# RMS-norm cross-partition sum of squares moved from one fp32 matmul to two fp32r matmuls on a split operand

A Trainium2 kernel in raw Bass, reviewed for correctness before it was run.

## The reference

~~~python
import math
import jax, jax.numpy as jnp
from jax import lax
import numpy as np
D_MODEL = 1024
BATCH = 1
SEQ = 512
DEPTH = 2
N_A_LAYERS = DEPTH // 2
N_B_LAYERS = DEPTH - N_A_LAYERS
CONV_WIDTH = 31
FOX_HEADS = 16
FOX_HEAD_DIM = D_MODEL // FOX_HEADS
MEM_LEN = 256
MEM_HEADS = 4
MEM_HEAD_DIM = D_MODEL // MEM_HEADS
D_FF = 4 * D_MODEL
Q_BLOCK = 128
RMS_EPS = 1e-6
LN_EPS = 1e-5
def rmsnorm(x, g):
    xf = x.astype(jnp.float32)
    y = xf * lax.rsqrt(jnp.mean(xf * xf, axis=-1, keepdims=True) + RMS_EPS)
    return (y * g.astype(jnp.float32)).astype(x.dtype)
def layernorm(x, g, b):
    xf = x.astype(jnp.float32)
    mu = jnp.mean(xf, axis=-1, keepdims=True)
    var = jnp.mean(jnp.square(xf - mu), axis=-1, keepdims=True)
    y = (xf - mu) * lax.rsqrt(var + LN_EPS)
    return (y * g.astype(jnp.float32) + b.astype(jnp.float32)).astype(x.dtype)
def conformer_conv(h, w_pw1, b_pw1, w_dw, b_dw, ln_g, ln_b, w_pw2, b_pw2):
    u = h @ w_pw1 + b_pw1
    a, gate = jnp.split(u, 2, axis=-1)
    u = a * jax.nn.sigmoid(gate)
    u = lax.conv_general_dilated(
        u, w_dw[:, None, :].astype(u.dtype),
        window_strides=(1,), padding=[(CONV_WIDTH - 1, 0)],
        dimension_numbers=("NWC", "WIO", "NWC"),
        feature_group_count=D_MODEL) + b_dw
    u = jax.nn.silu(layernorm(u, ln_g, ln_b))
    return u @ w_pw2 + b_pw2
def fox_attention(h, w_q, w_o, k, v, c_bhs):
    B, S, _ = h.shape
    nb = S // Q_BLOCK
    q = (h @ w_q).reshape(B, nb, Q_BLOCK, FOX_HEADS, FOX_HEAD_DIM).transpose(1, 0, 2, 3, 4)
    c_q = c_bhs.reshape(B, FOX_HEADS, nb, Q_BLOCK).transpose(2, 0, 1, 3)
    key_pos = jnp.arange(S)
    scale = 1.0 / math.sqrt(FOX_HEAD_DIM)
    def block(args):
        qi, ci, i = args
        s = jnp.einsum("bqhd,bkhd->bhqk", qi, k).astype(jnp.float32) * scale
        s = s + (ci[..., :, None] - c_bhs[:, :, None, :])
        q_pos = i * Q_BLOCK + jnp.arange(Q_BLOCK)
        mask = key_pos[None, :] <= q_pos[:, None]
        s = jnp.where(mask[None, None], s, -jnp.inf)
        p = jax.nn.softmax(s, axis=-1)
        return jnp.einsum("bhqk,bkhd->bqhd", p.astype(v.dtype), v)
    out = lax.map(block, (q, c_q, jnp.arange(nb)))
    out = out.transpose(1, 0, 2, 3, 4).reshape(B, S, D_MODEL)
    return out @ w_o
def memory_cross_attention(h, mem_n, w_q, w_k, w_v, w_o):
    B, S, _ = h.shape
    q = (h @ w_q).reshape(B, S, MEM_HEADS, MEM_HEAD_DIM)
    k = (mem_n @ w_k).reshape(B, MEM_LEN, MEM_HEADS, MEM_HEAD_DIM)
    v = (mem_n @ w_v).reshape(B, MEM_LEN, MEM_HEADS, MEM_HEAD_DIM)
    s = jnp.einsum("bshd,bmhd->bhsm", q, k).astype(jnp.float32) / math.sqrt(MEM_HEAD_DIM)
    p = jax.nn.softmax(s, axis=-1)
    o = jnp.einsum("bhsm,bmhd->bshd", p.astype(v.dtype), v).reshape(B, S, D_MODEL)
    return o @ w_o
def sqrelu_mlp(h, w1, w2):
    return jnp.square(jax.nn.relu(h @ w1)) @ w2
def first_inputs(seed: int = 0) -> dict:
    key = jax.random.key(seed)
    ks = iter(jax.random.split(key, 40))
    def nrm(shape, scale):
        return jax.random.normal(next(ks), shape, jnp.float32) * scale
    def gain(shape):
        return 1.0 + nrm(shape, 0.05)
    D = D_MODEL
    return {
        "x": nrm((BATCH, SEQ, D), 1.0),
        "mem": nrm((BATCH, MEM_LEN, D), 1.0),
        "norm_mix_g": gain((DEPTH, D)),
        "norm_mem_g": gain((DEPTH, D)),
        "norm_memsrc_g": gain((DEPTH, D)),
        "norm_ff_g": gain((DEPTH, D)),
        "mem_wq": nrm((DEPTH, D, D), D ** -0.5),
        "mem_wk": nrm((DEPTH, D, D), D ** -0.5),
        "mem_wv": nrm((DEPTH, D, D), D ** -0.5),
        "mem_wo": nrm((DEPTH, D, D), 0.5 * D ** -0.5),
        "ff_w1": nrm((DEPTH, D, D_FF), D ** -0.5),
        "ff_w2": nrm((DEPTH, D_FF, D), 0.5 * D_FF ** -0.5),
        "conv_pw1_w": nrm((N_A_LAYERS, D, 2 * D), D ** -0.5),
        "conv_pw1_b": nrm((N_A_LAYERS, 2 * D), 0.02),
        "conv_dw_w": nrm((N_A_LAYERS, CONV_WIDTH, D), CONV_WIDTH ** -0.5),
        "conv_dw_b": nrm((N_A_LAYERS, D), 0.02),
        "conv_ln_g": gain((N_A_LAYERS, D)),
        "conv_ln_b": nrm((N_A_LAYERS, D), 0.02),
        "conv_pw2_w": nrm((N_A_LAYERS, D, D), 0.5 * D ** -0.5),
        "conv_pw2_b": nrm((N_A_LAYERS, D), 0.02),
        "kv_norm_g": gain((D,)),
        "kvf_w": nrm((D, 2 * D + FOX_HEADS), D ** -0.5),
        "fgate_b": 3.0 + nrm((FOX_HEADS,), 0.5),
        "fox_wq": nrm((N_B_LAYERS, D, D), D ** -0.5),
        "fox_wo": nrm((N_B_LAYERS, D, D), 0.5 * D ** -0.5),
        "final_norm_g": gain((D,)),
    }
def first_block(x, mem, norm_mix_g, norm_mem_g, norm_memsrc_g, norm_ff_g,
              mem_wq, mem_wk, mem_wv, mem_wo, ff_w1, ff_w2,
              conv_pw1_w, conv_pw1_b, conv_dw_w, conv_dw_b, conv_ln_g, conv_ln_b,
              conv_pw2_w, conv_pw2_b,
              kv_norm_g, kvf_w, fgate_b, fox_wq, fox_wo, final_norm_g):
    B, S, D = x.shape
    k = v = c_bhs = None
    for l in range(DEPTH):
        if l == N_A_LAYERS:
            hk = rmsnorm(x, kv_norm_g)
            kvf = hk @ kvf_w
            k = kvf[..., :D].reshape(B, S, FOX_HEADS, FOX_HEAD_DIM)
            v = kvf[..., D:2 * D].reshape(B, S, FOX_HEADS, FOX_HEAD_DIM)
            log_f = jax.nn.log_sigmoid((kvf[..., 2 * D:] + fgate_b).astype(jnp.float32))
            c_bhs = jnp.cumsum(log_f, axis=1).transpose(0, 2, 1)
        h = rmsnorm(x, norm_mix_g[l])
        if l < N_A_LAYERS:
            a = l
            x = x + conformer_conv(h, conv_pw1_w[a], conv_pw1_b[a], conv_dw_w[a], conv_dw_b[a],
                                   conv_ln_g[a], conv_ln_b[a], conv_pw2_w[a], conv_pw2_b[a])
        else:
            bl = l - N_A_LAYERS
            x = x + fox_attention(h, fox_wq[bl], fox_wo[bl], k, v, c_bhs)
        h = rmsnorm(x, norm_mem_g[l])
        mem_n = rmsnorm(mem, norm_memsrc_g[l])
        x = x + memory_cross_attention(h, mem_n, mem_wq[l], mem_wk[l], mem_wv[l], mem_wo[l])
        h = rmsnorm(x, norm_ff_g[l])
        x = x + sqrelu_mlp(h, ff_w1[l], ff_w2[l])
    return rmsnorm(x, final_norm_g)
N_MIXERS = 2
N_HEADS = 16
HEAD_DIM = D_MODEL // N_HEADS
CONV_WIDTH_2 = 3
BRANCHES = ((128, 1), (512, 4), (2048, 16))
NUM_BUCKETS = 32
MAX_DISTANCE = 2048
D_FF_2 = ((8 * D_MODEL // 3 + 255) // 256) * 256
EPS = 1e-6
NEG_INF = -1e30
def rms_norm(x, g):
    xf = x.astype(jnp.float32)
    y = xf * lax.rsqrt(jnp.mean(xf * xf, axis=-1, keepdims=True) + EPS)
    return (y * g.astype(jnp.float32)).astype(x.dtype)
def t5_bucket(dist):
    exact = NUM_BUCKETS // 2
    df = jnp.maximum(dist, 1).astype(jnp.float32)
    large = exact + (jnp.log(df / exact) / math.log(MAX_DISTANCE / exact)
                     * (NUM_BUCKETS - exact)).astype(jnp.int32)
    large = jnp.minimum(large, NUM_BUCKETS - 1)
    return jnp.where(dist < exact, dist, large)
def short_conv_mixer(h, w_in, conv_k, w_out):
    b, c, u = jnp.split(h @ w_in, 3, axis=-1)
    y = lax.conv_general_dilated(
        c * u, conv_k[:, None, :].astype(u.dtype),
        window_strides=(1,), padding=[(CONV_WIDTH_2 - 1, 0)],
        dimension_numbers=("NWC", "WIO", "NWC"),
        feature_group_count=D_MODEL)
    return (b * y) @ w_out
def dilated_branch(q, k, v, rel_bias, window, dilation):
    bsz, seq, nh, dh = q.shape
    blk = window // dilation
    L = seq // dilation
    nb = -(-L // blk)
    Lp = nb * blk
    def sub(t):
        t = t.reshape(bsz, L, dilation, nh, dh).transpose(0, 2, 1, 3, 4)
        t = jnp.pad(t, ((0, 0), (0, 0), (0, Lp - L), (0, 0), (0, 0)))
        return t.reshape(bsz, dilation, nb, blk, nh, dh)
    def with_prev(t):
        prev = jnp.pad(t, ((0, 0), (0, 0), (1, 0), (0, 0), (0, 0), (0, 0)))[:, :, :-1]
        return jnp.concatenate([prev, t], axis=3)
    qb = sub(q)
    kk = with_prev(sub(k))
    vv = with_prev(sub(v))
    s = jnp.einsum("brnqhd,brnkhd->brnhqk", qb, kk,
                   preferred_element_type=jnp.float32) * (HEAD_DIM ** -0.5)
    qi = jnp.arange(blk)[:, None]
    ki = jnp.arange(2 * blk)[None, :]
    rel = qi + blk - ki
    band = (rel >= 0) & (rel <= blk)
    valid_start = (jnp.arange(nb)[:, None, None] > 0) | (ki >= blk)[None]
    mask = band[None] & valid_start
    bias = rel_bias[t5_bucket(jnp.clip(rel, 0) * dilation)]
    s = s + bias.transpose(2, 0, 1).astype(jnp.float32)
    s = jnp.where(mask[:, None], s, NEG_INF)
    lse = jax.nn.logsumexp(s, axis=-1)
    p = jnp.exp(s - lse[..., None])
    o = jnp.einsum("brnhqk,brnkhd->brnqhd", p.astype(v.dtype), vv,
                   preferred_element_type=jnp.float32)
    o = o.reshape(bsz, dilation, Lp, nh, dh)[:, :, :L]
    o = o.transpose(0, 2, 1, 3, 4).reshape(bsz, seq, nh, dh)
    lse = lse.transpose(0, 1, 2, 4, 3).reshape(bsz, dilation, Lp, nh)[:, :, :L]
    lse = lse.transpose(0, 2, 1, 3).reshape(bsz, seq, nh)
    return o, lse
def dilated_attention_mixer(h, w_qkv, w_out, rel_bias):
    bsz, seq, _ = h.shape
    qkv = (h @ w_qkv).reshape(bsz, seq, 3, N_HEADS, HEAD_DIM)
    q, k, v = qkv[:, :, 0], qkv[:, :, 1], qkv[:, :, 2]
    outs, lses = [], []
    for window, dilation in BRANCHES:
        o, l = dilated_branch(q, k, v, rel_bias, window, dilation)
        outs.append(o)
        lses.append(l)
    alpha = jax.nn.softmax(jnp.stack(lses, axis=0), axis=0)
    o = jnp.sum(alpha[..., None] * jnp.stack(outs, axis=0), axis=0)
    return o.reshape(bsz, seq, D_MODEL).astype(h.dtype) @ w_out
def swiglu(h, w_gate, w_up, w_down):
    return (jax.nn.silu(h @ w_gate) * (h @ w_up)) @ w_down
def second_inputs(seed: int = 0) -> dict:
    key = jax.random.key(seed)
    ks = jax.random.split(key, 14)
    n_conv = (DEPTH + 1) // 2
    n_attn = DEPTH // 2
    f32 = jnp.float32
    nrm = lambda k, shape, scale: jax.random.normal(k, shape, f32) * scale
    return {
        "x": nrm(ks[0], (BATCH, SEQ, D_MODEL), 1.0),
        "mix_norm": 1.0 + nrm(ks[1], (DEPTH, D_MODEL), 0.05),
        "ffn_norm": 1.0 + nrm(ks[2], (DEPTH, D_MODEL), 0.05),
        "final_norm": 1.0 + nrm(ks[3], (D_MODEL,), 0.05),
        "conv_w_in": nrm(ks[4], (n_conv, D_MODEL, 3 * D_MODEL), D_MODEL ** -0.5),
        "conv_kernel": nrm(ks[5], (n_conv, CONV_WIDTH_2, D_MODEL), CONV_WIDTH_2 ** -0.5),
        "conv_w_out": nrm(ks[6], (n_conv, D_MODEL, D_MODEL), D_MODEL ** -0.5),
        "attn_w_qkv": nrm(ks[7], (n_attn, D_MODEL, 3 * D_MODEL), D_MODEL ** -0.5),
        "attn_w_out": nrm(ks[8], (n_attn, D_MODEL, D_MODEL), D_MODEL ** -0.5),
        "rel_bias": nrm(ks[9], (NUM_BUCKETS, N_HEADS), 0.2),
        "ffn_w_gate": nrm(ks[10], (DEPTH, D_MODEL, D_FF_2), D_MODEL ** -0.5),
        "ffn_w_up": nrm(ks[11], (DEPTH, D_MODEL, D_FF_2), D_MODEL ** -0.5),
        "ffn_w_down": nrm(ks[12], (DEPTH, D_FF_2, D_MODEL), D_FF_2 ** -0.5),
    }
def second_block(x, mix_norm, ffn_norm, final_norm, conv_w_in, conv_kernel, conv_w_out,
              attn_w_qkv, attn_w_out, rel_bias, ffn_w_gate, ffn_w_up, ffn_w_down):
    for i in range(DEPTH):
        h = rms_norm(x, mix_norm[i])
        j = i // N_MIXERS
        if i % N_MIXERS == 0:
            x = x + short_conv_mixer(h, conv_w_in[j], conv_kernel[j], conv_w_out[j])
        else:
            x = x + dilated_attention_mixer(h, attn_w_qkv[j], attn_w_out[j], rel_bias)
        h = rms_norm(x, ffn_norm[i])
        x = x + swiglu(h, ffn_w_gate[i], ffn_w_up[i], ffn_w_down[i])
    return rms_norm(x, final_norm)
def setup_inputs(seed=0):
    out = dict(first_inputs(seed))
    for name, value in second_inputs(seed + 1).items():
        if name != "x":
            out[name + "_2"] = value
    return out
def reference(
    x, mem, norm_mix_g, norm_mem_g, norm_memsrc_g, norm_ff_g, mem_wq, mem_wk, mem_wv, mem_wo,
    ff_w1, ff_w2, conv_pw1_w, conv_pw1_b, conv_dw_w, conv_dw_b, conv_ln_g, conv_ln_b,
    conv_pw2_w, conv_pw2_b, kv_norm_g, kvf_w, fgate_b, fox_wq, fox_wo, final_norm_g, mix_norm_2,
    ffn_norm_2, final_norm_2, conv_w_in_2, conv_kernel_2, conv_w_out_2, attn_w_qkv_2,
    attn_w_out_2, rel_bias_2, ffn_w_gate_2, ffn_w_up_2, ffn_w_down_2,
):
    x = first_block(
        x, mem, norm_mix_g, norm_mem_g, norm_memsrc_g, norm_ff_g, mem_wq, mem_wk, mem_wv,
        mem_wo, ff_w1, ff_w2, conv_pw1_w, conv_pw1_b, conv_dw_w, conv_dw_b, conv_ln_g,
        conv_ln_b, conv_pw2_w, conv_pw2_b, kv_norm_g, kvf_w, fgate_b, fox_wq, fox_wo,
        final_norm_g,
    )
    return second_block(
        x, mix_norm_2, ffn_norm_2, final_norm_2, conv_w_in_2, conv_kernel_2, conv_w_out_2,
        attn_w_qkv_2, attn_w_out_2, rel_bias_2, ffn_w_gate_2, ffn_w_up_2, ffn_w_down_2,
    )
_drawn_inputs = setup_inputs
def setup_inputs(seed=0):
    import zlib
    import numpy as np
    out = dict(_drawn_inputs(seed))
    spreads = {}
    factors = {'norm_mem_g': 8.0,
     'norm_memsrc_g': 6.78,
     'conv_pw1_b': 4.607,
     'conv_ln_b': 5.295,
     'kv_norm_g': 3.771,
     'rel_bias_2': 3.053}
    for name, (base, spread) in spreads.items():
        noise = np.random.default_rng([zlib.crc32(name.encode()), seed]).standard_normal(out[name].shape)
        drawn = base * np.exp(spread * noise) if base else spread * noise
        out[name] = __import__('jax').numpy.asarray(drawn.astype(out[name].dtype))
    for name, factor in factors.items():
        out[name] = (out[name] * factor).astype(out[name].dtype)
    return out
~~~

## The kernel before

This version passed the check below.

Parts that the change does not touch are left out, as marked.

~~~python
from contextlib import ExitStack, contextmanager
import numpy as np
import concourse.bass as bass
from concourse import mybir
P = 128
F32 = mybir.dt.float32
F32R = mybir.dt.float32r
ALU = mybir.AluOpType
ACT = mybir.ActivationFunctionType
AX_X = mybir.AxisListType.X
D = 1024
S = 512
DC = D // P
TB = S // P
MEM = 256
MB = MEM // P
D_FF = 4 * D
D_FF2 = 2816
TAPS = 31
PAD = TAPS - 1
DVE_PAIRS = 3
CONV_PE = dict(psum_read=2)
ACC = 0
UNIT_A, UNIT_B, UNIT_C = 2, 4, 6
TURN_UNIT = (UNIT_C, UNIT_A)
MEAN, VARIANCE = ACC, ACC + 1
KV = dict(tiles=4, part_hi=2, part_lo=2)
ROUNDS = [(0, 5), (5, 5), (10, 5), (15, 4), (19, 4), (23, 4), (27, 4)]
HEADS, HEAD_DIM = 16, 64
MEM_HEADS, MEM_HEAD_DIM = 4, 256
BUCKETS, MAX_DISTANCE = 32, 2048
BRANCHES = ((128, 1), (512, 4), (2048, 16))
RMS_EPS, LN_EPS = 1e-6, 1e-5
MASKED = -2.0 ** 100
EVEN, ODD = 0, 1
PAIRS = HEADS // 2
SCORED = (0, 2, 3, 1)
SHIFTED = ((EVEN, 0), (ODD, 3), (EVEN, 3), (ODD, 2), (ODD, 0), (EVEN, 2), (ODD, 1), (EVEN, 1))
EXPD = ((EVEN, 0), (ODD, 3), (ODD, 2), (ODD, 0), (EVEN, 3), (ODD, 1), (EVEN, 1), (EVEN, 2))
SUMMED = ((ODD, 2), (ODD, 0), (EVEN, 0), (EVEN, 2))
NORMED = ((ODD, 2), (ODD, 3), (ODD, 0), (ODD, 1), (EVEN, 1), (EVEN, 2), (EVEN, 3), (EVEN, 0))
TURNED = ((ODD, 1), (ODD, 0), (EVEN, 1), (EVEN, 0))
TURNED_KEYS = ((0,), (1, 3, 2))
TURNED_COLS = ((0, 512), (512, 1280))
WO_AHEAD = 2
SLOTS = 4
COLS = 512
GCOLS = 640
SBUF_BASE = 16640
GROUP = {
    "relu2": dict(psum_read=2, t_ready=2, part_hi=2, part_lo=2),
    "gate": dict(psum_read=2, gated=1, t_ready=1, part_hi=1, part_lo=1),
    "glu": dict(psum_read=2, gated=1, t_ready=1),
    "glu_split": dict(psum_read=2, gated=1, t_ready=1, part_hi=1, part_lo=1),
    "cu": dict(psum_read=2, step=4),
    "bmul": dict(psum_read=2, t_ready=2, part_hi=2, part_lo=2),
    "proj": dict(psum_read=2, part_hi=2, part_lo=2),
    "add": dict(psum_read=2),
}
STATS = dict(pe_side=1, act_side=1, rstd_ready=1)
MEM_ROWS = dict(act_side=3, step=3)
MEM_TURN = dict(pe_side=2, part_hi=2, part_lo=2)
PARTIAL_SUMS = (1, 2, 2)
LN_CENTRED = dict(pe_side=1, step=7, squared=4)
LN_SUM = dict(pe_side=1, act_side=1)
LN_SCALED = dict(rstd_ready=1, step=4, gated=4, part_hi=4, part_lo=4)
GATES_SPLIT = dict(act_side=1, step=2)
GATES = dict(pe_side=1, psum_read=2)
GATES_SUM = dict(act_side=3, step=3)
COLUMNS = dict(pe_side=1, step=1)
TWO_NORMS = dict(pe_side=2, act_side=2, rstd_ready=5)
PROLOGUE = dict(pe_side=1, step=1)
TURN_X = dict(pe_side=1)
FIRST_LO = dict(taken=2, part_lo=1)
ROWS = dict(pe_side=2, step=3)
WARM, WARM_BETWEEN = 6, 2
def prep_counts(first, n, split=True, squares=True, last=False, twice=False):
    c = {}
    if split:
# ... lines 80 to 87 left out
VECTORS = {}
# ... lines 89 to 99 left out
def distance_tables():
# ... lines 101 to 114 left out
    return onehot, np.tile(logcount[None, :], (HEADS, 1))
class Book:
# ... lines 117 to 129 left out
    def loop(self, n, per):
# ... lines 131 to 140 left out
        self.index, self.per = None, {}
def banks_of(b, units):
    return [4 * b.parity + n if units is None else units[n // 2] + n % 2 for n in range(4)]
def group_counts(kind, tiles, columns=False, reprep=None, **_):
    c = {**GROUP[kind], "tiles": tiles}
    if columns:
# ... lines 147 to 161 left out
        return c
    c = {k: TB * n for k in ("scored", "shifted", "expd", "normed")}
    c.update({k: 2 * n for k in ("summed", "turned", "turned_hi", "turned_lo")})
    c.update({k: PAIRS for k in ("out_hi", "out_lo")})
    c.update(weighed=n, tables=n // 4)
    return c
def schedule(b, e):
    step, psum_read, t_ready, part_lo = "step", "psum_read", "t_ready", "part_lo"
    def do(step, counts, *args, **kw):
        if step in e:
            e[step](*args, **kw)
        b.add(**counts)
    def groups(kind, src, rhs, dst=None, first=False, tiles=4, g=0, n=1, c0=None, **kw):
        for i in range(n):
            do("group", group_counts(kind, tiles, **kw), kind, src, g + i, rhs, dst, first and i == 0, tiles,
               at=(g if c0 is None else c0) + i, **kw)
            b.parity ^= 1
    def normed(kind, src, rhs, dst=None, n=1, **kw):
        do("group", {**group_counts(kind, 4), **STATS}, kind, src, 0, rhs, dst, True, 4, at=0, stats=True, **kw)
        b.parity ^= 1
        groups(kind, src, rhs, dst, n=n - 1, g=1, **kw)
    def add(src, rhs, gain=None, tiles=4, fresh=True, bias=None, row0=0, split=True,
            last=False, twice=None, after=None, since=0):
        for g in range(2):
            if after == "fox" and g:
                do("keys_back", {})
            do("group", group_counts("add", tiles), "add", src, g, rhs, None, fresh and g == 0, tiles,
               at=g, bias=bias, row0=row0, after=after if g == 0 else None, since=since,
               behind=after if g else None,
               free=((psum_read, -2), (part_lo, -2)) if since and g else None)
            b.parity ^= 1
            if gain is not None:
                do("prep", prep_counts(2 * g, 2, split, last=last, twice=twice is not None), gain, 2 * g, 2, split,
                   last=last, twice=twice)
    def keys(layer, g, unit, **kw):
        do("kv", KV, f"mem_wk{layer}", g, "km", unit, **kw)
    def values(layer, g, unit, **kw):
        do("kv", KV, f"mem_wv{layer}", g, "vm", unit, **kw)
    def mem_attention(layer, next_gain):
# ... lines 201 to 204 left out
    def ff(layer, next_gain, twice=None):
# ... lines 206 to 218 left out
        add(down, "mid", gain=next_gain, row0=(rounds - 1) * D, twice=twice)
    def swiglu(layer, next_gain, last=False):
        src, down = f"glu2{layer}", f"down2{layer}"
        normed("gate", src, "h", "mid", n=4)
# ... lines 223 to 228 left out
    def gain(name, layer=0):
        return VECTORS[name] + DC * layer
    def glu(g, gate, value, kind="glu", **kw):
        do("group", group_counts(kind, 4), kind, "pw1", g, "h", None, False, 4, at=g, units=(gate, value), **kw)
    pair_taps = [(p, k) for p in range(DVE_PAIRS) for k in range(TAPS)]
# ... lines 234 to 342 left out
def build_in(nc, A, out, ctx):
    def sem(name):
        return ctx.enter_context(nc.semaphore(name))
    KB = 1024
    place = [SBUF_BASE]
    def region(nbytes):
        place[0] += nbytes
        assert place[0] <= nc.sbuf_usable_end
        return place[0] - nbytes
    def at(name, shape, dt, offset):
        return nc.alloc_sbuf_tensor_at(name, shape, dt, offset=offset)
    rows, n_rows = vector_rows()
    R_X, R_H, R_MID = region(16 * KB), region(32 * KB), region(32 * KB)
    R_ST, R_W = region(16 * KB), region(32 * KB)
    R_A0, R_A1, R_T = region(32 * KB), region(32 * KB), region(8 * KB)
    x = at("x", [P, DC, S], F32, R_X)
    h_hi, h_lo = at("h_hi", [P, DC, S], F32R, R_H), at("h_lo", [P, DC, S], F32R, R_H + 16 * KB)
    mid_hi, mid_lo = at("mid_hi", [P, DC, S], F32R, R_MID), at("mid_lo", [P, DC, S], F32R, R_MID + 16 * KB)
    stage = at("stage", [P, SLOTS, 2, COLS], F32, R_ST)
    w_hi = at("w_hi", [P, SLOTS, 2, COLS], F32R, R_W)
    w_lo = at("w_lo", [P, SLOTS, 2, COLS], F32R, R_W + 16 * KB)
    q_hi, q_lo = at("q_hi", [P, DC, S], F32R, R_A0), at("q_lo", [P, DC, S], F32R, R_A0 + 16 * KB)
    k_hi, k_lo = at("k_hi", [P, DC, S], F32R, R_A1), at("k_lo", [P, DC, S], F32R, R_A1 + 16 * KB)
    t = at("t", [P, 4, S], F32, R_T)
    R_ACC = region(2 * KB)
    rstd, acc = at("rstd", [P, S], F32, region(2 * KB)), at("acc", [P, S], F32, R_ACC)
    ident, ones = at("ident", [P, P], F32, region(512)), at("ones", [P, P], F32, region(512))
    mask = at("mask", [P, P], F32, region(512))
    vec = at("vec", [P, n_rows], F32, region((n_rows * 4 + 31) // 32 * 32))
    small = at("small", [P, 64], F32, region(256))
    xnat = at("xnat", [P, TB, D], F32, R_MID)
    vrow = at("vrow", [P, 4, P], F32, R_A0)
    g_tab = at("g_tab", [HEADS, GCOLS], F32, R_A1)
    g_log = at("g_log", [HEADS, GCOLS], F32, R_A1 + 3 * KB)
    onehot_sb = at("onehot_sb", [BUCKETS, GCOLS], F32, R_A1 + 6 * KB)
    relb = at("relb", [BUCKETS, HEADS], F32, R_A1 + 9 * KB)
    memn = at("memn", [P, MB, D], F32, R_A0 + 8 * KB)
    junk = at("junk", [P, D], F32, R_MID + 28 * KB)
    hm_hi = at("hm_hi", [P, DC, MEM], F32R, R_A0 + 16 * KB)
    hm_lo = at("hm_lo", [P, DC, MEM], F32R, R_A0 + 24 * KB)
    km_hi, km_lo = at("km_hi", [P, DC, MEM], F32R, R_A1), at("km_lo", [P, DC, MEM], F32R, R_A1 + 8 * KB)
    vm_hi, vm_lo = at("vm_hi", [P, MB, D], F32R, R_A1 + 16 * KB), at("vm_lo", [P, MB, D], F32R, R_A1 + 24 * KB)
    sq = at("sq", [P, DC, S], F32, R_MID)
    u_pad = at("u_pad", [P, 2 * DVE_PAIRS, PAD + S], F32, R_MID)
    u_hi = at("u_hi", [P, 2, PAD + S], F32R, R_MID + 13056)
# ... lines 388 to 396 left out
    WID = 1280
# ... lines 398 to 410 left out
    def free_slots(b):
        return (b.count["tiles"] + WO_AHEAD) % SLOTS // 2
    def wo_stage(b, j, after):
        slot, _v = loaded_at(b, j)
        return (slot + 2) % SLOTS if after in ("fox", "dil") and j >= WO_AHEAD else slot
    operand = {"h": (h_hi, h_lo), "mid": (mid_hi, mid_lo), "q": (q_hi, q_lo), "k": (k_hi, k_lo),
               "hm": (hm_hi, hm_lo), "km": (km_hi, km_lo), "vm": (vm_hi, vm_lo), "v": (v_hi, v_lo)}
    ps = ctx.enter_context(nc.psum_tensor("ps", [P, 8, S], F32))
    negc_dram = nc.dram_tensor("negc_dram", (HEADS, S), F32, kind="Internal").ap()
    g_dram = nc.dram_tensor("g_dram", (HEADS, GCOLS), F32, kind="Internal").ap()
    skew_dram = nc.dram_tensor("skew_dram", (HEADS, P * GCOLS), F32, kind="Internal").ap()
    keys_dram = nc.dram_tensor("keys_dram", (P, 8 * D), F32, kind="Internal").ap()
# ... lines 423 to 461 left out
    TILES = dry.count["tiles"]
# ... lines 463 to 497 left out
    ROWS_IN = 16 * (len(row_loads) - 1)
    FIRST_ROWS = rows[0][2]
# ... lines 500 to 562 left out
    def _(pool):
# ... lines 564 to 570 left out
        pool.affine_select(out=mask[:, :], in_=mask[:, :], compare_op=ALU.is_ge, fill=MASKED,
                           base=0, pattern=[[-1, P]], channel_multiplier=1).then_inc(consts, 1)
        def group(kind, src, g, rhs, dst, fresh, tiles, after=None, **_):
            for j in range(0 if after is None else 2 if after == "mem" else tiles, tiles):
                tile(j)
        def tile(j, after=None):
            slot, _v = loaded_at(b, j)
            pool.wait_ge(tile_hi, b.at("tiles", j + 1))
# ... lines 579 to 597 left out
        def attend(kind):
            offs, widths, _keys, _pt = attention_shape(kind)
            if kind == "mem":
                for h in range(MEM_HEADS):
                    for i in range(TB - 1):
                        pool.wait_ge(summed, b.at("summed", TB * h + i + 1))
                        row, n = prob_m[h % 2][:, offs[i]:offs[i] + widths[i]], 4 * (h % 2) + i
                        pool.tensor_scalar(row, row, small[:, 24 + n:25 + n], None, ALU.mult).then_inc(normed_p, 1)
# ... lines 606 to 610 left out
            for p in range(PAIRS):
                for eo, i in NORMED:
                    pool.wait_ge(summed, b.at("summed", 4 * p + SUMMED.index((eo, i // 2 * 2)) + 1))
                    k = 2 * (p % 2) + eo
                    row = prob[k][:, offs[i]:offs[i] + widths[i]]
# ... lines 616 to 623 left out
    def _(pe):
# ... lines 625 to 629 left out
        attention = None
        def sums(bank, of=acc):
            pe.matmul(ps[:, bank, :], ones[:, :], of[:, :], start=True, stop=True).then_inc(pe_side, 1)
        def group(kind, src, g, rhs, dst, fresh, tiles, stats=False, rows=None, width=S, settled=False,
                  columns=False, since=0, two_norms=False, early=None,
# ... lines 635 to 643 left out
            for j in range(tiles):
# ... lines 645 to 674 left out
                            pe.wait_ge(shifted, a.at("shifted", 2 * TB * heads))
                            weigh(heads - 2, ODD)
                            turn(heads - 1, ODD)
                            weigh(heads - 2, EVEN)
                    if j == 1:
                        if after == "mem":
                            turn(heads - 1)
                            weigh(heads - 2)
                        else:
                            turn(heads - 1, EVEN)
                    if j == 2:
                        if after == "mem":
                            weigh(heads - 1)
                        else:
                            weigh(heads - 1, ODD)
                            weigh(heads - 1, EVEN)
                    pe.wait_ge(out_lo, a.at("out_lo", (j + 1) * heads // tiles))
                if (stats or two_norms) and j == tiles - 1:
                    pe.wait_ge(step, summed or b.at("step"))
                    pe.wait_ge(psum_read, b.at("psum_read"))
                    sums(4 - base)
                    if two_norms:
                        sums(5 - base, rstd)
                if columns and j == tiles - 1:
                    pe.wait_ge(rstd_ready, b.at("rstd_ready"))
                    pe.wait_ge(psum_read, b.at("psum_read"))
                    for i in range(TB):
                        last = pe.transpose(ps[:, 4 - base, i * P:(i + 1) * P], rstd[:, i * P:(i + 1) * P], ident[:, :])
                    last.then_inc(pe_side, 1)
                if fresh and not (first_group and j == 0):
                    pe.wait_ge(part_lo, b.at("part_lo", j + 1 - tiles - since))
                slot, _v = loaded_at(b, j)
                if first_group and j == 0:
                    pe.wait_ge(tile_hi, 1)
                    for ready, mov in ((part_hi, r_hi), (part_lo, r_lo)):
                        pe.wait_ge(ready, 1)
                        for a in range(2):
                            for n in range(4):
                                pe.matmul(ps[:, banks[n], :], w_hi[:, slot, a, n * P:(n + 1) * P], mov[:, a, :],
# ... lines 714 to 719 left out
                    last.then_inc(tiles_used, 1)
                    continue
                pe.wait_ge(tile_lo, b.at("tiles", j + 1))
                for a in range(2):
                    k = 2 * j + a
                    for n in range(rows or 4):
                        c = slice(n * P, (n + 1) * P)
                        if rows:
                            passes = ((r_hi[:, k, c], w_hi[:, slot, a, :]), (r_hi[:, k, c], w_lo[:, slot, a, :]),
                                      (r_lo[:, k, c], w_hi[:, slot, a, :]))
                        else:
                            passes = ((w_hi[:, slot, a, c], r_hi[:, k, :]), (w_hi[:, slot, a, c], r_lo[:, k, :]),
                                      (w_lo[:, slot, a, c], r_hi[:, k, :]))
                        for m, (lhs, mov) in enumerate(passes):
                            last = pe.matmul(ps[:, banks[n], 0:width], lhs, mov, start=k == 0 and m == 0,
                                             stop=k == 2 * tiles - 1 and m == 2)
                last.then_inc(tiles_used, 1)
            if stats:
                pe.wait_ge(act_side, b.at("act_side", 1))
            if two_norms:
                pe.wait_ge(act_side, b.at("act_side", 1))
                pe.wait_ge(rstd_ready, b.at("rstd_ready", 2))
            if columns:
                pe.wait_ge(step, b.at("step", 1))
        def warm(n):
            for _i in range(n):
                pe.matmul(ps[:, 1, 0:P], ident[:, :], ones[:, :], start=True, stop=True)
        def turn_pair(p):
            pe.wait_ge(x_in[p], 16)
            if p >= 2:
                pe.wait_ge(part_lo, p - 1)
                pe.wait_ge(taken, 2 * (p - 1))
            for c in (2 * p, 2 * p + 1):
                for i in range(TB):
                    last = pe.transpose(ps[:, 4 + c % 4, i * P:(i + 1) * P], xnat[:, i, c * P:(c + 1) * P], ident[:, :])
            last.then_inc(pe_side, 1)
        def prologue():
            pe.wait_ge(consts, 2)
            warm(WARM)
            pe.wait_ge(gain_in, 16)
            pe.transpose(ps[:, 2, 0:FIRST_ROWS], vrow[0:FIRST_ROWS, 0, :], ident[0:FIRST_ROWS, 0:FIRST_ROWS]).then_inc(pe_side, 1)
        def turn_x(p):
            if p < 2:
# ... lines 763 to 968 left out
        def output():
# ... lines 970 to 983 left out
            for i in range(TB - 1):
                turn(i, 1)
            pe.wait_ge(act_side, b.at("act_side", 1))
            turn(TB - 1, 1)
        schedule(b, dict(prologue=prologue, turn_x=turn_x, group=group, kv=kv, conv_pe=conv_pe,
                         ln_centred=ln_centred, ln_sum=ln_sum, gates=gates, attend=attend, output=output))
    @block.scalar
    def _(act):
        b = Book(act)
        def split_tiles(first, n, after=None):
            for m in range(first, first + n):
                if b.index is None and b.count.get("tiles", 0) + m >= TILES:
                    return
                slot, v = loaded_at(b, m)
                act.wait_ge(tile_loaded[slot], v)
                act.wait_ge(tiles_used, b.at("tiles", m - SLOTS + 1))
                act.activation(w_hi[:, slot], stage[:, wo_stage(b, m, after)], ACT.Copy).then_inc(tile_hi, 1)
        def root(bank, eps, to=rstd):
            act.activation(to[:, :], ps[:, bank, :], ACT.Sqrt, scale=1.0 / D, bias=eps_col(eps)).then_inc(act_side, 1)
        def load_sqrt():
            act.activation(small[:, 42:43], small[:, 40:41], ACT.Sqrt)
        def eps_col(eps):
            return small[:, 40:41] if eps == RMS_EPS else small[:, 41:42]
        def group(kind, src, g, rhs, dst, fresh, tiles, at=0, stats=False, rows=None, width=S, ahead=True,
                  reprep=None, two_norms=False, early=None, split_done=0, after=None, **_):
            if early in ("fox", "dil"):
                load_tables, exps, _turned, _out = pair_steps(early, 4 - 4 * b.parity)
                if early == "dil":
                    act.wait_ge(skewed, 16)
                for p in range(2):
                    act.wait_ge(tile_lo, b.at("tiles", 2 + p + 1))
                    load_tables(p)
            if ahead == WO_AHEAD:
                split_tiles(SLOTS, WO_AHEAD)
            elif ahead and reprep is None:
                split_tiles(SLOTS + split_done, tiles - 1 - split_done)
            if reprep is not None:
                for m in range(tiles):
                    if m < tiles - 1:
                        split_tiles(SLOTS + m, 1)
                    act.wait_ge(tiles_used, b.at("tiles", m + 1))
                    for c in (2 * m, 2 * m + 1):
                        last = act.activation(h_hi[:, c, :], x[:, c, :], ACT.Copy, scale=column(reprep + c))
# ... lines 1027 to 1030 left out
            if two_norms:
                act.wait_ge(pe_side, b.at("pe_side", 2))
                root(4 - 4 * b.parity, RMS_EPS, acc)
                act.wait_ge(rstd_ready, b.at("rstd_ready", 3))
                act.activation(rstd[:, :], rstd[:, :], ACT.Sqrt, scale=1.0 / D, bias=eps_col(RMS_EPS)).then_inc(act_side, 1)
            if kind in ("glu", "glu_split"):
                act.wait_ge(psum_read, b.at("psum_read", 1))
# ... lines 1038 to 1041 left out
            if kind == "glu_split":
                act.wait_ge(t_ready, b.at("t_ready", 1))
                act.activation(u_hi[:, :, PAD:PAD + S], t[:, 0:2, :], ACT.Copy).then_inc(part_hi, 1)
            if kind == "gate":
                act.wait_ge(psum_read, b.at("psum_read", 1))
                act.activation(t[:, 0:2, :], t[:, 0:2, :], ACT.Silu).then_inc(gated, 1)
                act.wait_ge(t_ready, b.at("t_ready", 1))
                act.activation(mid_hi[:, 2 * at:2 * at + 2, :], t[:, 2:4, :], ACT.Copy).then_inc(part_hi, 1)
            if kind in ("relu2", "bmul"):
                for a in range(2):
                    act.wait_ge(t_ready, b.at("t_ready", a + 1))
                    act.activation(mid_hi[:, 4 * at + 2 * a:4 * at + 2 * a + 2, :], t[:, 2 * a:2 * a + 2, :],
                                   ACT.Copy).then_inc(part_hi, 1)
            if early == "mem":
                exps, norm_last, _turned, _out = attention_steps(4 - 4 * b.parity)
# ... lines 1057 to 1062 left out
            if kind == "proj":
                for a, (to, frm) in enumerate(proj_parts(dst, 0, at, width)):
                    act.wait_ge(psum_read, b.at("psum_read", a + 1))
                    act.activation(to, frm, ACT.Copy).then_inc(part_hi, 1)
            if ahead and ahead != WO_AHEAD:
                split_tiles(SLOTS + tiles - 1, 1)
        def kv(src, g, dst, unit, ahead=True, out_first=False, **_):
            if ahead:
                split_tiles(SLOTS, KV["tiles"] - 1)
# ... lines 1072 to 1074 left out
            for a, to in enumerate(kv_parts_of(dst, g, 0)):
                act.activation(to, ps[:, unit + a, :], ACT.Copy).then_inc(part_hi, 1)
            if ahead:
                split_tiles(SLOTS + KV["tiles"] - 1, 1)
# ... lines 1079 to 1093 left out
        def mem_rows():
            act.wait_ge(mem_in, 16)
            for i in range(MB):
                act.activation(junk[:, :], memn[:, i, :], ACT.Square, accum_out=small[:, i:i + 1]).then_inc(act_side, 1)
                act.wait_ge(act_side, b.at("act_side", i + 1))
            act.activation(small[:, 2:4], small[:, 0:2], ACT.Sqrt, scale=1.0 / D, bias=eps_col(RMS_EPS)).then_inc(act_side, 1)
            act.wait_ge(step, b.at("step"))
            act.dma_start(g_dram, g_tab[:, :]).then_inc(g_out, 16)
# ... lines 1102 to 1118 left out
        def diag_hi_first():
            taps = vec[:, VECTORS["conv_dw_w"]:VECTORS["conv_dw_w"] + TAPS * DC].rearrange("p (k c) -> p c k", c=DC)
            act.activation(tap_hi[:, :, :], taps[:, 2 * DVE_PAIRS:, :], ACT.Copy).then_inc(tap_parts, 1)
            diagonal_rounds(0, 2)
        def conv_pe():
# ... lines 1124 to 1142 left out
        def first_squares(p):
# ... lines 1144 to 1147 left out
            act.activation(t[:, a:a + 2, :], x[:, 2 * p:2 * p + 2, :], ACT.Square).then_inc(squared, 1)
        def prep(gain, first, n, split, squares=True, whole=False, last=False, twice=None):
            scale_x = last
            if last:
# ... lines 1152 to 1218 left out
        def gates_split():
            act.wait_ge(gates_in, 32)
            act.wait_ge(step, b.at("step", 1))
            act.activation(wf_hi[:, :, 0:HEADS], wf[:, :, :], ACT.Copy).then_inc(act_side, 1)
        def gates_sum():
            act.wait_ge(step, b.at("step", 1))
            act.activation(f_t[:, 1, :], f_t[:, 0, :], ACT.Abs).then_inc(act_side, 1)
            act.wait_ge(act_side, b.at("act_side", 1))
            act.activation(f_t[:, 1, :], f_t[:, 1, :], ACT.Exp, scale=-1.0).then_inc(act_side, 1)
            act.wait_ge(act_side, b.at("act_side", 2))
            act.activation(f_t[:, 1, :], f_t[:, 1, :], ACT.Ln, bias=1.0).then_inc(act_side, 1)
        def gates_out():
            act.wait_ge(step, b.at("step"))
# ... lines 1232 to 1237 left out
        def attention_steps(sb):
# ... lines 1239 to 1248 left out
            def norm_last(h):
                i, n = TB - 1, 4 * (h % 2) + TB - 1
                row = prob_m[h % 2][:, offs[i]:offs[i] + widths[i]]
                act.wait_ge(summed, b.at("summed", TB * (h + 1)))
                act.activation(row, row, ACT.Copy, scale=small[:, 24 + n:25 + n]).then_inc(normed_last, 1)
            def turned_parts(h):
                act.wait_ge(turned, b.at("turned", h + 1))
                if h >= 2:
                    act.wait_ge(weighed, b.at("weighed", h - 1))
                act.activation(pt_hi_m[h % 2][:, :], flat(ps[:, ob:ob + 3, :], MB * S), ACT.Copy).then_inc(turned_hi, 1)
            def out_parts(h):
                act.wait_ge(weighed, b.at("weighed", h + 1))
                to, frm = out_of("mem", h, q_hi, ob)
                act.activation(to, frm, ACT.Copy).then_inc(out_hi, 1)
            return exps, norm_last, turned_parts, out_parts
        def pair_steps(kind, sb):
# ... lines 1265 to 1284 left out
            def turned_parts(p, eo, piece):
# ... lines 1286 to 1291 left out
                act.activation(pt_hi[eo][:, first:end], flat(ps[:, ob:ob + 3, :], WID)[:, first:end],
                               ACT.Copy).then_inc(turned_hi, 1)
            def out_parts(p):
                if not 0 <= p < PAIRS:
                    return
                act.wait_ge(weighed, b.at("weighed", 2 * p + 2))
                to, frm = out_of(kind, p, q_hi, ob)
                act.activation(to, frm, ACT.Copy).then_inc(out_hi, 1)
            return load_tables, exps, turned_parts, out_parts
        def attend(kind):
# ... lines 1302 to 1341 left out
        def output():
            act.wait_ge(pe_side, b.at("pe_side", TB + 1))
            act.activation(small[:, 4:8], ps[:, 2 * TB - 1, 0:TB], ACT.Sqrt, scale=1.0 / D,
                           bias=eps_col(RMS_EPS)).then_inc(act_side, 1)
            act.wait_ge(rstd_ready, b.at("rstd_ready", 1))
            for i in range(TB):
                act.wait_ge(pe_side, b.at("pe_side", TB + i + 2))
                act.activation(xnat[:, i, S:2 * S], ps[:, 2 * i + 1, :], ACT.Copy, scale=small[:, 4 + i:5 + i]).then_inc(gated, 1)
        schedule(b, dict(prologue=prologue, first_hi=first_hi, first_squares=first_squares, rows=rows, group=group, kv=kv, split_next=split_next, mem_rows=mem_rows, mem_turn=mem_turn, prep=prep,
                         first_tiles=split_tiles, prep_all=prep_all, tables_out=tables_out, skew=skew, diag_hi_first=diag_hi_first, ln_sum=ln_sum, keys_out=keys_out_dma, keys_back=keys_back_dma, conv_pe=conv_pe,
# ... lines 1352 to 1354 left out
    @block.vector
    def _(dve):
        b = Book(dve)
        rstd2 = rstd[:, :].unsqueeze(1).broadcast_to([P, 2, S])
        def lo_of(to, value, hi):
            return dve.tensor_tensor(to, value, hi.bitcast(F32), ALU.subtract)
        def lo_of_h(gain, pair, in_banks=False):
            for c in (2 * pair, 2 * pair + 1):
                value = ps[:, 4 + c % 4, :] if in_banks else x[:, c, :]
                last = dve.scalar_tensor_tensor(out=h_lo[:, c, :], in0=value, scalar=column(gain + c),
                                                in1=h_hi[:, c, :].bitcast(F32), op0=ALU.mult, op1=ALU.subtract)
            return last
        def settle():
            dve.wait_ge(psum_read, b.at("psum_read"))
            dve.wait_ge(t_ready, b.at("t_ready"))
            dve.wait_ge(part_lo, b.at("part_lo"))
            dve.wait_ge(step, b.at("step"))
        def group(kind, src, g, rhs, dst, fresh, tiles, at=0, stats=False, rows=None, width=S, scale=None,
                  bias=None, columns=False, reprep=None, two_norms=False, early=None, units=None, **_):
            base, banks = 4 * b.parity, banks_of(b, units)
            before = 0
            if reprep is not None:
                before = tiles
                for m in range(tiles):
                    dve.wait_ge(part_hi, b.at("part_hi", m + 1))
                    lo_of_h(reprep, m).then_inc(part_lo, 1)
            if early == "mem":
                peak, over_sum, _turned, _out = attention_steps(4 - base)
                for i in range(TB):
                    peak(0, i)
                for i in range(TB):
                    over_sum(0, i)
            if early in ("fox", "dil"):
                shift, over_sum, _turned, _out = pair_steps(early, 4 - base)
                dve.wait_ge(tiles_used, b.at("tiles", 2))
                for eo, i in SHIFTED:
                    shift(0, eo, i)
                for eo, i in SUMMED:
                    over_sum(0, eo, i)
            if columns:
                dve.wait_ge(pe_side, b.at("pe_side", 1))
                dve.tensor_copy(small[:, 4:8], ps[:, 4 - base, :].rearrange("p (i s) -> p i s", i=TB)[:, :, 0]
                                ).then_inc(step, 1)
            if stats:
                dve.wait_ge(act_side, b.at("act_side", 1))
                dve.reciprocal(rstd[:, :], rstd[:, :]).then_inc(rstd_ready, 1)
            if two_norms:
                dve.wait_ge(act_side, b.at("act_side", 1))
                dve.reciprocal(acc[:, :], acc[:, :]).then_inc(rstd_ready, 1)
                dve.wait_ge(rstd_ready, b.at("rstd_ready", 1))
                dve.tensor_tensor(rstd[:, :], ps[:, 5 - base, :], acc[:, :], ALU.mult).then_inc(rstd_ready, 1)
                dve.wait_ge(rstd_ready, b.at("rstd_ready", 2))
                dve.tensor_tensor(rstd[:, :], rstd[:, :], acc[:, :], ALU.mult).then_inc(rstd_ready, 1)
                dve.wait_ge(act_side, b.at("act_side", 2))
                dve.reciprocal(rstd[:, :], rstd[:, :]).then_inc(rstd_ready, 1)
                dve.wait_ge(rstd_ready, b.at("rstd_ready", 4))
                dve.tensor_tensor(rstd[:, :], rstd[:, :], acc[:, :], ALU.mult).then_inc(rstd_ready, 1)
            dve.wait_ge(rstd_ready, b.at("rstd_ready", 5 if two_norms else 1 if stats else 0))
            settle()
            dve.wait_ge(tiles_used, b.at("tiles", tiles))
            for a in range(2):
                bank, here = ps[:, banks[2 * a]:banks[2 * a] + 2, :], t[:, 2 * a:2 * a + 2, :]
                if kind in ("glu", "glu_split") and a == 1:
# ... lines 1418 to 1446 left out
            if kind == "glu_split":
                dve.wait_ge(part_hi, b.at("part_hi", 1))
                lo_of(u_lo[:, :, PAD:PAD + S], t[:, 0:2, :], u_hi[:, :, PAD:PAD + S]).then_inc(part_lo, 1)
            if kind == "gate":
                dve.wait_ge(psum_read, b.at("psum_read", 2))
# ... lines 1452 to 1454 left out
                cs = slice(2 * at, 2 * at + 2)
                lo_of(mid_lo[:, cs, :], t[:, 2:4, :], mid_hi[:, cs, :]).then_inc(part_lo, 1)
            if kind in ("relu2", "bmul"):
                for a in range(2):
# ... lines 1459 to 1466 left out
                for a in range(2):
                    here, cs = t[:, 2 * a:2 * a + 2, :], slice(4 * at + 2 * a, 4 * at + 2 * a + 2)
                    dve.wait_ge(part_hi, b.at("part_hi", a + 1))
                    lo_of(mid_lo[:, cs, :], here, mid_hi[:, cs, :]).then_inc(part_lo, 1)
            if kind == "proj":
                for a, ((to, frm), (hi, _f)) in enumerate(zip(proj_parts(dst, 1, at, width), proj_parts(dst, 0, at, width))):
                    dve.wait_ge(part_hi, b.at("part_hi", before + a + 1))
                    lo_of(to, frm, hi).then_inc(part_lo, 1)
            if kind == "cu":
                dve.wait_ge(psum_read, b.at("psum_read", 2))
# ... lines 1477 to 1495 left out
        def first_lo(gain, p):
            dve.wait_ge(pe_side, p + 2)
            dve.tensor_copy(x[:, 2 * p + 1, :], ps[:, 5 + 2 * (p % 2), :]).then_inc(taken, 1)
            dve.wait_ge(part_hi, p + 1)
            lo_of_h(gain, p, True).then_inc(part_lo, 1)
            dve.tensor_copy(x[:, 2 * p, :], ps[:, 4 + 2 * (p % 2), :]).then_inc(taken, 1)
        def first_sum(p):
# ... lines 1503 to 1513 left out
        def mem_rows():
            dve.wait_ge(act_side, b.at("act_side", 3))
            dve.reciprocal(small[:, 2:4], small[:, 2:4]).then_inc(step, 1)
            dve.wait_ge(step, b.at("step", 1))
# ... lines 1518 to 1529 left out
        def kv(src, g, dst, unit, **_):
            for a, (to, hi) in enumerate(zip(kv_parts_of(dst, g, 1), kv_parts_of(dst, g, 0))):
                dve.wait_ge(part_hi, b.at("part_hi", a + 1))
                lo_of(to, ps[:, unit + a, :], hi).then_inc(part_lo, 1)
        def take(p, a, done, to=acc):
            if p == 0:
                dve.tensor_tensor(to[:, :], t[:, a, :], t[:, a + 1, :], ALU.add).then_inc(step, 1)
# ... lines 1537 to 1540 left out
            return done + 2
        def prep(gain, first, n, split, squares=True, whole=False, last=False, twice=None):
            done = 0
            if twice is not None:
# ... lines 1545 to 1777 left out
INPUTS = ["x", "mem", "norm_mix_g", "norm_mem_g", "norm_memsrc_g", "norm_ff_g", "mem_wq", "mem_wk", "mem_wv",
# ... lines 1779 to 1783 left out
def kernel(**inputs):
# ... lines 1785 to 1788 left out
    for name in INPUTS:
        a = np.ascontiguousarray(inputs[name])
        arrays[f"in_{name}"] = a
        aps[name] = nc.dram_tensor(f"in_{name}", a.shape, mybir.dt.from_np(a.dtype), kind="ExternalInput").ap()
    out = nc.dram_tensor("out", (1, S, D), F32, kind="ExternalOutput").ap()
# ... lines 1794 to 1797 left out
~~~

## The change

The RMS-norm statistics sum per-partition partial squares across partitions with a matmul against a ones matrix. For every `stats=True` group after the first, the change splits `acc` into an fp32r high part and an fp32r residual, then accumulates two fp32r matmuls in one PSUM bank in place of the fp32 matmul. The high part is placed over `rstd`, the residual over `acc`, and the ones matrix gets an fp32r alias, so no extra SBUF is needed. The first group keeps its old path, and a new count table `STATS_SPLIT` carries the extra `act_side` and `step` increments.

~~~diff
--- before.py
+++ after.py
@@ -57,8 +57,9 @@
     "proj": dict(psum_read=2, part_hi=2, part_lo=2),
     "add": dict(psum_read=2),
 }
 STATS = dict(pe_side=1, act_side=1, rstd_ready=1)
+STATS_SPLIT = dict(pe_side=1, act_side=2, step=1, rstd_ready=1)
 MEM_ROWS = dict(act_side=3, step=3)
 MEM_TURN = dict(pe_side=2, part_hi=2, part_lo=2)
 PARTIAL_SUMS = (1, 2, 2)
 LN_CENTRED = dict(pe_side=1, step=7, squared=4)
@@ -176,9 +177,10 @@
             do("group", group_counts(kind, tiles, **kw), kind, src, g + i, rhs, dst, first and i == 0, tiles,
                at=(g if c0 is None else c0) + i, **kw)
             b.parity ^= 1
     def normed(kind, src, rhs, dst=None, n=1, **kw):
-        do("group", {**group_counts(kind, 4), **STATS}, kind, src, 0, rhs, dst, True, 4, at=0, stats=True, **kw)
+        counts = STATS if "first_group" in kw else STATS_SPLIT
+        do("group", {**group_counts(kind, 4), **counts}, kind, src, 0, rhs, dst, True, 4, at=0, stats=True, **kw)
         b.parity ^= 1
         groups(kind, src, rhs, dst, n=n - 1, g=1, **kw)
     def add(src, rhs, gain=None, tiles=4, fresh=True, bias=None, row0=0, split=True,
             last=False, twice=None, after=None, since=0):
@@ -364,10 +366,14 @@
     q_hi, q_lo = at("q_hi", [P, DC, S], F32R, R_A0), at("q_lo", [P, DC, S], F32R, R_A0 + 16 * KB)
     k_hi, k_lo = at("k_hi", [P, DC, S], F32R, R_A1), at("k_lo", [P, DC, S], F32R, R_A1 + 16 * KB)
     t = at("t", [P, 4, S], F32, R_T)
     R_ACC = region(2 * KB)
-    rstd, acc = at("rstd", [P, S], F32, region(2 * KB)), at("acc", [P, S], F32, R_ACC)
-    ident, ones = at("ident", [P, P], F32, region(512)), at("ones", [P, P], F32, region(512))
+    R_RSTD = region(2 * KB)
+    rstd, acc = at("rstd", [P, S], F32, R_RSTD), at("acc", [P, S], F32, R_ACC)
+    sum_hi, sum_lo = at("sum_hi", [P, S], F32R, R_RSTD), at("sum_lo", [P, S], F32R, R_ACC)
+    R_ONES = region(512)
+    ident, ones = at("ident", [P, P], F32, region(512)), at("ones", [P, P], F32, R_ONES)
+    ones_r = at("ones_r", [P, P], F32R, R_ONES)
     mask = at("mask", [P, P], F32, region(512))
     vec = at("vec", [P, n_rows], F32, region((n_rows * 4 + 31) // 32 * 32))
     small = at("small", [P, 64], F32, region(256))
     xnat = at("xnat", [P, TB, D], F32, R_MID)
@@ -689,11 +695,16 @@
                             weigh(heads - 1, ODD)
                             weigh(heads - 1, EVEN)
                     pe.wait_ge(out_lo, a.at("out_lo", (j + 1) * heads // tiles))
                 if (stats or two_norms) and j == tiles - 1:
-                    pe.wait_ge(step, summed or b.at("step"))
                     pe.wait_ge(psum_read, b.at("psum_read"))
-                    sums(4 - base)
+                    if stats and not first_group:
+                        pe.wait_ge(step, b.at("step", 1))
+                        pe.matmul(ps[:, 4 - base, :], ones_r[:, :], sum_hi[:, :], start=True, stop=False)
+                        pe.matmul(ps[:, 4 - base, :], ones_r[:, :], sum_lo[:, :], start=False, stop=True).then_inc(pe_side, 1)
+                    else:
+                        pe.wait_ge(step, summed or b.at("step"))
+                        sums(4 - base)
                     if two_norms:
                         sums(5 - base, rstd)
                 if columns and j == tiles - 1:
                     pe.wait_ge(rstd_ready, b.at("rstd_ready"))
@@ -734,9 +745,9 @@
                             last = pe.matmul(ps[:, banks[n], 0:width], lhs, mov, start=k == 0 and m == 0,
                                              stop=k == 2 * tiles - 1 and m == 2)
                 last.then_inc(tiles_used, 1)
             if stats:
-                pe.wait_ge(act_side, b.at("act_side", 1))
+                pe.wait_ge(act_side, b.at("act_side", 1 if first_group else 2))
             if two_norms:
                 pe.wait_ge(act_side, b.at("act_side", 1))
                 pe.wait_ge(rstd_ready, b.at("rstd_ready", 2))
             if columns:
@@ -1004,9 +1015,12 @@
             act.activation(small[:, 42:43], small[:, 40:41], ACT.Sqrt)
         def eps_col(eps):
             return small[:, 40:41] if eps == RMS_EPS else small[:, 41:42]
         def group(kind, src, g, rhs, dst, fresh, tiles, at=0, stats=False, rows=None, width=S, ahead=True,
-                  reprep=None, two_norms=False, early=None, split_done=0, after=None, **_):
+                  reprep=None, two_norms=False, early=None, split_done=0, after=None, first_group=False, **_):
+            if stats and not first_group:
+                act.wait_ge(step, b.at("step"))
+                act.activation(sum_hi[:, :], acc[:, :], ACT.Copy).then_inc(act_side, 1)
             if early in ("fox", "dil"):
                 load_tables, exps, _turned, _out = pair_steps(early, 4 - 4 * b.parity)
                 if early == "dil":
                     act.wait_ge(skewed, 16)
@@ -1369,9 +1383,10 @@
             dve.wait_ge(t_ready, b.at("t_ready"))
             dve.wait_ge(part_lo, b.at("part_lo"))
             dve.wait_ge(step, b.at("step"))
         def group(kind, src, g, rhs, dst, fresh, tiles, at=0, stats=False, rows=None, width=S, scale=None,
-                  bias=None, columns=False, reprep=None, two_norms=False, early=None, units=None, **_):
+                  bias=None, columns=False, reprep=None, two_norms=False, early=None, units=None,
+                  first_group=False, **_):
             base, banks = 4 * b.parity, banks_of(b, units)
             before = 0
             if reprep is not None:
                 before = tiles
@@ -1394,10 +1409,13 @@
             if columns:
                 dve.wait_ge(pe_side, b.at("pe_side", 1))
                 dve.tensor_copy(small[:, 4:8], ps[:, 4 - base, :].rearrange("p (i s) -> p i s", i=TB)[:, :, 0]
                                 ).then_inc(step, 1)
+            if stats and not first_group:
+                dve.wait_ge(act_side, b.at("act_side", 1))
+                lo_of(sum_lo[:, :], acc[:, :], sum_hi[:, :]).then_inc(step, 1)
             if stats:
-                dve.wait_ge(act_side, b.at("act_side", 1))
+                dve.wait_ge(act_side, b.at("act_side", 1 if first_group else 2))
                 dve.reciprocal(rstd[:, :], rstd[:, :]).then_inc(rstd_ready, 1)
             if two_norms:
                 dve.wait_ge(act_side, b.at("act_side", 1))
                 dve.reciprocal(acc[:, :], acc[:, :]).then_inc(rstd_ready, 1)
~~~

## The check

The check is the build for the chip, then a run in the instruction-level simulator with its race detector on. The run must end, and the outputs must be finite and agree with the reference within bounds. The ways it can end:

A. it passes
B. a data race: two accesses to the same memory (SBUF, PSUM or DRAM) that nothing orders, a PSUM bank conflict among them
C. a semaphore race: a wait that different increments can meet, or an increment or clear that is not ordered with a wait and can change what the wait sees
D. deadlock or hang: instructions wait on each other for ever, whether the build finds the cycle, the simulator stops, or the run times out
E. NaN or inf turns up in an output or on the way
F. wrong values: finite, but they differ from the reference by more than the check allows
G. a read of memory that was never written or still holds another tile's data, or an access out of bounds
H. the build refuses the kernel: no space, an operand or instruction that the hardware rules do not allow, or a check of the builder such as low-precision accumulation
I. the chip stops the program with an error

## The review, before the run

**Ordering of the new chain.** Let `step` be V and `act_side` be W at group entry.
- ScalarE waits `b.at("step")` = V, the value PE formerly waited for before reading `acc`, so `acc` is complete. It writes `sum_hi` and raises `act_side` to W+1.
- VectorE waits W+1, writes `sum_lo` in place over `acc`, and raises `step` to V+1. ScalarE's read of `acc` is finished by then. The instruction reads and writes the same elements in the same order, so the alias is harmless.
- PE waits V+1 and issues both matmuls, with `pe_side` on the second. ScalarE's write of `sum_hi` reaches PE through VectorE's wait.
- `root` follows `pe_side`, so it overwrites `rstd` (the bytes of `sum_hi`) only after PE has read them. It raises `act_side` to W+2.
- VectorE's reciprocal and PE's tail both wait W+2.

**Counts.** Two `act_side`, one `step`, one `pe_side` and one `rstd_ready` match `STATS_SPLIT`. The first group takes the old branch on PE, ScalarE and VectorE and keeps `STATS`. `settle()` waits only for V, which is enough.

**Dictionary merge.** `{**group_counts(kind, 4), **counts}` now overrides `step`. Kind "cu" has `step=4`, so `normed("cu", ...)` would lose increments. However, the only short convolution follows the double norm, and that path uses `TWO_NORMS`, which has no `step`. The kinds expected in `normed` ("proj", "relu2", "gate", and "glu" as first group) carry none. This relies partly on schedule lines left out.

**Earlier overwrite of `rstd`.** The old path wrote it only after PE's sum; now `sum_hi` lands at group entry, behind `step` alone. Old readers include VectorE's scaling of PSUM and PE's `columns` transposes. The scaling is covered because later groups call `settle()`, which waits `psum_read`, before the add and the `prep` that raises `step`. The transposes are covered by VectorE's `pe_side` wait before its own `step`. The write is therefore ordered after both.

**Later readers of `acc`.** It now holds the residual after a stats group. The double norm, layer norm and output refill it first. The next `take` that writes it follows VectorE's wait for W+2, hence PE's read.

**Deadlock.** ScalarE now waits for `step` before splitting the next tiles. The stats group's own four tiles were split a group ahead (`SLOTS` = 4), and the last `step` needs only earlier ScalarE work. PE runs j = 0 to 2 without the sum, which frees slots for `split_tiles(SLOTS, 3)`. At j = 3 it needs only V+1. No cycle appears.

**PSUM.** Both matmuls write bank `4 - base`, with `start=True, stop=False` then `start=False, stop=True`. The open tile accumulation is in the other four banks, and the Trainium skill's PSUM page limits a `first_mm` clear to its own bank. The `psum_read` wait before the first write is kept, and the tail wait holds the bank until `root` has read it.

**Layout and dtypes.** Swapping the regions of `ident` and `ones` leaves the total unchanged. `sum_hi` and `sum_lo` cover all 128 by 512 elements. Shapes match existing fp32r matmuls: 128 stationary columns, 512 moving.

**Numerics.** The value 1.0 survives fp32r rounding. The high part plus the rounded residual keeps nearly all of an fp32 value, as in the existing weight and activation split, and the error in `rstd` is negligible.

**Least trusted place.** `ones_r` is read as F32R, but the bytes are filled through the F32 tensor `ones`; no instruction writes the F32R name. A builder rule that an fp32r operand must be written as fp32r would refuse it. The kernel already parks keys in `keys_dram`, declared F32, and brings them back by DMA on ScalarE's queue. The Trainium skill's DMA page confines casts to GpSimd, and a float32r destination counts as a cast. The keys must therefore already return through an F32 view before being read as F32R, which suggests no such refusal, at least for bytes brought back by DMA from `keys_dram`.

Second is a hidden direct use of `stats=True` with the old `STATS`, which would shift `step` and `act_side`. The central `normed` helper makes that unlikely.

Chances: A 81%, B 5%, C 2%, D 3%, E 0.5%, F 2%, G 1%, H 5%, I 0.5%.

Forecast: A

## The result

The version read memory that it had not written, or went out of bounds.

~~~text
RuntimeError: Attempt to read data for sbuf tensor ones_r_68 (id: 25) accessed memory that's potentially conflicting with
  - ones_67 (line 355, 
~~~

## The repair

A later version passed the same check. Against the failing version:

~~~diff
--- before.py
+++ after.py
@@ -364,21 +364,20 @@
     w_hi = at("w_hi", [P, SLOTS, 2, COLS], F32R, R_W)
     w_lo = at("w_lo", [P, SLOTS, 2, COLS], F32R, R_W + 16 * KB)
     q_hi, q_lo = at("q_hi", [P, DC, S], F32R, R_A0), at("q_lo", [P, DC, S], F32R, R_A0 + 16 * KB)
     k_hi, k_lo = at("k_hi", [P, DC, S], F32R, R_A1), at("k_lo", [P, DC, S], F32R, R_A1 + 16 * KB)
     t = at("t", [P, 4, S], F32, R_T)
     R_ACC = region(2 * KB)
     R_RSTD = region(2 * KB)
     rstd, acc = at("rstd", [P, S], F32, R_RSTD), at("acc", [P, S], F32, R_ACC)
     sum_hi, sum_lo = at("sum_hi", [P, S], F32R, R_RSTD), at("sum_lo", [P, S], F32R, R_ACC)
-    R_ONES = region(512)
-    ident, ones = at("ident", [P, P], F32, region(512)), at("ones", [P, P], F32, R_ONES)
-    ones_r = at("ones_r", [P, P], F32R, R_ONES)
+    ident, ones_r = at("ident", [P, P], F32, region(512)), at("ones", [P, P], F32R, region(512))
+    ones = ones_r[:, :].bitcast(F32)
     mask = at("mask", [P, P], F32, region(512))
     vec = at("vec", [P, n_rows], F32, region((n_rows * 4 + 31) // 32 * 32))
     small = at("small", [P, 64], F32, region(256))
     xnat = at("xnat", [P, TB, D], F32, R_MID)
     vrow = at("vrow", [P, 4, P], F32, R_A0)
     g_tab = at("g_tab", [HEADS, GCOLS], F32, R_A1)
     g_log = at("g_log", [HEADS, GCOLS], F32, R_A1 + 3 * KB)
     onehot_sb = at("onehot_sb", [BUCKETS, GCOLS], F32, R_A1 + 6 * KB)
     relb = at("relb", [BUCKETS, HEADS], F32, R_A1 + 9 * KB)
~~~

## Why

**The fault.** The change lays two SBUF tensors over the same 512 bytes per partition:

`ident, ones = at("ident", [P, P], F32, region(512)), at("ones", [P, P], F32, R_ONES)`
`ones_r = at("ones_r", [P, P], F32R, R_ONES)`

Each `at` call is a separate `nc.alloc_sbuf_tensor_at`, so the simulator sees two tensors at one address. It refuses a matmul's read of bytes that still belong to an earlier tile.

The name `ones_r` is new in this change, so no unchanged line can mention it, and every use is in the diff. There are three: the allocation and the two matmuls `pe.matmul(ps[:, 4 - base, :], ones_r[:, :], sum_hi[:, :], start=True, stop=False)` and its `sum_lo` partner. Both matmuls are reads. No instruction writes through `ones_r`. The constant is filled under the name `ones`, in a line left out above; `warm` and `sums` read it under that name in the version that passed.

**How the message comes about.** The `ones` bytes are filled at the start and belong to `ones`. The first group takes the old branch and calls `sums`, which reads `ones[:, :]`. The first `normed` group without `first_group` then reaches the new branch at `j == tiles - 1`. Its first matmul reads `ones_r`, and the run stops with "Attempt to read data for sbuf tensor ones_r_68" conflicting with "ones_67". No wait or semaphore could help, because the read is under a name that nothing ever wrote.

**Why the other new aliases are accepted.** `sum_hi` lies over `rstd` and `sum_lo` over `acc` in the same manner. Each is written under its own name before PE reads it: ScalarE's `act.activation(sum_hi[:, :], acc[:, :], ACT.Copy)` and VectorE's `lo_of(sum_lo[:, :], acc[:, :], sum_hi[:, :])`. Afterwards `root` writes `rstd` under its own name before VectorE's reciprocal reads it. The repair leaves these lines as they were, and that version passed.

**The repair.** One tensor now owns the bytes, `at("ones", [P, P], F32R, region(512))`, bound to `ones_r`. The F32 name becomes a view of it: `ones = ones_r[:, :].bitcast(F32)`. The fill through `ones` is now a write of the same tensor that the matmuls read.

Dropping `R_ONES` also puts `ident` back in front of `ones`. That order has nothing to do with the fault.

The repair changes the tensor's identity, not the constant's value or the order of any instruction. In that sense it puts right what the checker tracks and not a wrong number. It is still the proper form, because the tool can now follow the fill into the fp32r read. Since the repaired version passed with no other change, the `STATS_SPLIT` counts, the two-pass sum and the fp32r read of bytes filled through an F32 view all met the check.

**Not settled.** The message is cut off, and the lines shown do not tell which layer's group was the first to fail.

## On a chip

The second name for the `ones` bytes should do no harm on a chip: `ones_r` names the very bytes that `ones` was filled in, and PE already waits for `consts` in `prologue` before its first read of `ones`. The Trainium skill's "SBUF — State Buffer" page says that an operand is a start address with steps and counts, so a tensor's name plays no part there. The failing version itself was not run on a chip.

## The review in hindsight

The review named the right place and the decisive fact: "`ones_r` is read as F32R, but the bytes are filled through the F32 tensor `ones`; no instruction writes the F32R name." It tied that fact to a builder rule on dtypes (H, 5%) and gave G 1%.

It then discounted the danger by way of `keys_dram`. That argument concerns only dtype. It says nothing of whether the simulator lets one allocation read bytes that another owns, and that was never asked.

A single test would have told the new aliases apart: is each name written before it is read? `sum_hi` and `sum_lo` are, and `ones_r` is not. The kernel also showed the safe idiom in `lo_of`, which reads an F32R tensor as F32 with `hi.bitcast(F32)` and not through a second allocation.

The work on ordering, counts, PSUM and numerics was not contradicted: the repair left the code it covers as it was, and that version passed.

## What to carry to other kernels

When a change adds a second tensor over existing bytes, list for both names every read, and the last write to those bytes before it. A name that is only ever read can fail in the simulator, however surely the other name was filled. The overlays accepted here are for reuse: a name is read after a write under that same name, made after the other name's last write, and the order between engines has still to be checked. For the simulator's check of names, the same data can be read under another dtype through a `bitcast` view of one tensor; whether the data suit that dtype has still to be checked, since a view converts nothing.
